# A change to a kernel

A Trainium2 kernel in raw Bass. Each change is traced through the code before it is run; then its result is given, and at the end why.

## The inputs

From the reference program:

~~~python
D_MODEL = 2048
BATCH = 1
SEQ = 256
DEPTH = 2
N_EVEN = (DEPTH + 1) // 2
N_ODD = DEPTH // 2
GLA_HEADS = 4
GLA_DK = 128
GLA_DV = 256
GLA_GATE_RANK = 16
GLA_TAU = 16.0
GLA_CHUNK = 64
DIL_PAIRS = ((128, 1), (512, 4), (2048, 16))
DIL_GROUPS = len(DIL_PAIRS)
DIL_HEADS = 4
DIL_HEAD_DIM = 128
DIL_BLOCK = 128
MLSTM_HEADS = 4
MLSTM_DQK = 128
MLSTM_DV = 256
MLSTM_CONV = 4
MLSTM_CHUNK = 64
MLA_HEADS = 8
MLA_Q_RANK = 512
MLA_KV_RANK = 512
MLA_NOPE = 128
MLA_ROPE = 64
MLA_DV = 128
ROPE_THETA = 10000.0
ATTN_BLOCK = 128
FFN_HIDDEN = -((-8 * D_MODEL) // (3 * 256)) * 256
DEEPNORM_ALPHA = (2.0 * DEPTH) ** 0.25
DEEPNORM_BETA = (8.0 * DEPTH) ** -0.25
GLA_QK_W = GLA_HEADS * GLA_DK
GLA_V_W = GLA_HEADS * GLA_DV
DIL_W = DIL_GROUPS * DIL_HEADS * DIL_HEAD_DIM
EVEN_SPLITS = (GLA_QK_W, GLA_QK_W, GLA_V_W, GLA_GATE_RANK, GLA_V_W, DIL_W, DIL_W, DIL_W)
EVEN_IN = sum(EVEN_SPLITS)
EVEN_OUT = GLA_V_W + DIL_HEADS * DIL_HEAD_DIM
MQK_W = MLSTM_HEADS * MLSTM_DQK
def setup_inputs(seed=0):
    out = dict(first_inputs(seed))
    for name, value in second_inputs(seed + 1).items():
        if name != "x":
            out[name + "_2"] = value
    return out
def setup_inputs(seed=0):
    import zlib
    import numpy as np
    out = dict(_drawn_inputs(seed))
    spreads = {}
    factors = {'even_gla_bg': 6.011,
     'even_gla_norm_g': 8.0,
     'odd_conv_b': 8.0,
     'odd_mlstm_bi': 64.0,
     'odd_mlstm_norm_g': 111.268,
     'odd_mla_qnorm_g': 8.0,
     'odd_mla_kvnorm_g': 8.0,
     'ssm_lam_re_2': 200.0,
     'ssm_lam_im_2': 36.944,
     'ssm_log_dt_2': 42.504,
     'ssm_b_re_2': 51.008,
     'ssm_b_im_2': 51.752,
     'ssm_c_re_2': 50.016,
     'ssm_c_im_2': 51.064,
     'b_glu_2': 2.671,
     'na_rpb_2': 2.883}
    for name, (base, spread) in spreads.items():
        noise = np.random.default_rng([zlib.crc32(name.encode()), seed]).standard_normal(out[name].shape)
        drawn = base * np.exp(spread * noise) if base else spread * noise
        out[name] = __import__('jax').numpy.asarray(drawn.astype(out[name].dtype))
    for name, factor in factors.items():
        out[name] = (out[name] * factor).astype(out[name].dtype)
    return out
~~~

## The kernel

This version passes the check below. Parts that the changes do not touch are left out, as marked.

~~~python
from collections import Counter
from contextlib import ExitStack, contextmanager
import math
import numpy as np
import concourse.bass as bass
from concourse import mybir
F32 = mybir.dt.float32
F32R = mybir.dt.float32r
I32 = mybir.dt.int32
ACT = mybir.ActivationFunctionType
ALU = mybir.AluOpType
AX_X = mybir.AxisListType.X
P = 128
TOK = 256
TT = TOK // P
D = 2048
KT_D = D // P
BLK = 512
UNIT = 1024
RAW_SLOTS = 8
SPLIT_SLOTS = 4
CHUNK = 64
NEG = -1e30
# ... lines 24 to 30 left out
ALPHA = 4.0 ** 0.25
EVEN_N = 7696
ODD_N = 4168
# ... lines 34 to 36 left out
class Count:
# ... lines 38 to 41 left out
        self.end = 0
    def until(self, unit):
        return self.now("unit", unit - self.n["unit"])
    def freed(self, block):
        v = block // 2 + 1
        return v if self.i is None else v + self.i * (self.per["block"] // 2)
    def now(self, name, add=0, each=1, times=1):
        v = times * ((self.n[name] + add) // each)
        if self.i is None or not self.per.get(name):
            return v
        return v + self.i * (times * self.per[name] // each)
    @contextmanager
    def loop(self, eng, trips, per):
        start = Counter(self.n)
        with eng.Fori(0, trips) as i:
            self.i, self.per = i, per
            yield i
            self.i, self.per = None, {}
        for name in list(self.n):
            done = self.n[name] - start[name]
            assert done == per.get(name, 0), (name, done, per)
            self.n[name] += done * (trips - 1)
        self.end += per["unit"] * (trips - 1)
def units_of(kts, cols):
    most = max(1, UNIT // cols)
    n = -(-kts // most)
    size = -(-kts // n)
    return [(k, min(size, kts - k)) for k in range(0, kts, size)]
def build(nc, A, out, upto=99):
    ctx = ExitStack()
    base = -(-nc.sbuf_base // 64) * 64
    ctx.enter_context(nc.sbuf_tensor("all_sbuf", [P, (nc.sbuf_usable_end - base) // 4 - 16], F32))
    def at(name, word, shape, dt=F32):
        assert base + 4 * (word + int(np.prod(shape[1:]))) <= nc.sbuf_usable_end, name
        return nc.alloc_sbuf_tensor_at(name, shape, dt, offset=base + 4 * word)
    def sem(name):
        return ctx.enter_context(nc.semaphore(name))
    raw = at("weights_raw", 0, [P, RAW_SLOTS, UNIT])
    w_hi = at("weights_hi", 8192, [P, SPLIT_SLOTS, UNIT], F32R)
    w_lo = at("weights_lo", 12288, [P, SPLIT_SLOTS, UNIT], F32R)
    x = at("x", 16384, [P, TT, D])
    SCR = 20480
    aT_hi = at("act_hi", SCR, [P, KT_D, TOK], F32R)
    aT_lo = at("act_lo", SCR + 4096, [P, KT_D, TOK], F32R)
# ... lines 86 to 93 left out
    def scr(off, shape, dt=F32):
        n_view[0] += 1
        assert off + int(np.prod(shape[1:])) <= 12288
        return at(f"scratch_{n_view[0]}", SCR + off, shape, dt)
    def big(off, shape, dt=F32):
        n_view[0] += 1
        assert BIG + off + int(np.prod(shape[1:])) <= BIG_END
        return at(f"big_{n_view[0]}", BIG + off, shape, dt)
    psum = ctx.enter_context(nc.psum_tensor("psum", [P, 8, BLK], F32))
# ... lines 103 to 106 left out
    lo_ready = sem("lo_ready")
    w_used = sem("w_used")
    acc_free = [sem("acc_free0"), sem("acc_free1")]
# ... lines 110 to 124 left out
    def ready(name):
        if name not in named:
            named[name] = sem(name)
        return named[name]
    def unit_load(sp, c, src, cols):
        u = c.n["unit"]
        slot = u % RAW_SLOTS
        nk = src.shape[1]
        if u >= RAW_SLOTS:
            sp.wait_ge(lo_ready, c.now("unit", 1 - RAW_SLOTS))
        sp.dma_start(raw[:, slot, :nk * cols].rearrange("p (k n) -> p k n", n=cols), src).then_inc(landed[slot], 16)
        c.n["unit"] += 1
    def block_load(sp, c, w, row0, kts, col0, cols):
        for k, nk in units_of(kts, cols):
            src = w[bass.ds(row0 + k * P, nk * P), bass.ds(col0, cols)]
            unit_load(sp, c, src.rearrange("(k p) n -> p k n", p=P), cols)
    def unit_hi(act, c, size):
        u = c.n["unit"]
        act.wait_ge(landed[u % RAW_SLOTS], c.now("unit", RAW_SLOTS, RAW_SLOTS, 16))
        if u >= SPLIT_SLOTS:
            act.wait_ge(w_used, c.now("unit", 1 - SPLIT_SLOTS))
        nc.scalar.copy(w_hi[:, u % SPLIT_SLOTS, :size], raw[:, u % RAW_SLOTS, :size]).then_inc(hi_ready, 1)
        c.n["unit"] += 1
    def unit_lo(dve, c, size):
        u = c.n["unit"]
        dve.wait_ge(hi_ready, c.now("unit", 1))
        nc.vector.tensor_tensor(w_lo[:, u % SPLIT_SLOTS, :size], raw[:, u % RAW_SLOTS, :size],
                                w_hi[:, u % SPLIT_SLOTS, :size].bitcast(F32), ALU.subtract).then_inc(lo_ready, 1)
        c.n["unit"] += 1
    def block_split(one, eng, c, kts, cols, between=None):
        us = units_of(kts, cols)
        for j, (_, nk) in enumerate(us):
            if between is not None and j == (len(us) + 1) // 2:
                between()
                between = None
            one(eng, c, nk * cols)
        c.end = c.n["unit"]
        c.n["block"] += 1
        if between is not None:
            between()
    def block_mm(pe, c, kts, cols, hi, lo, k0=0):
        b = c.n["block"]
        pair = b % 2
        if b >= 2:
            pe.wait_ge(acc_free[pair], c.freed(b - 2))
        for k, nk in units_of(kts, cols):
            s = c.n["unit"] % SPLIT_SLOTS
            pe.wait_ge(lo_ready, c.now("unit", 1))
            for j in range(nk):
                wh = w_hi[:, s, j * cols:(j + 1) * cols]
                wl = w_lo[:, s, j * cols:(j + 1) * cols]
                for m in range(TT):
                    ah = hi[:, k0 + k + j, m * P:(m + 1) * P]
                    al = lo[:, k0 + k + j, m * P:(m + 1) * P]
                    o = psum[:, 2 * pair + m, :cols]
                    nc.tensor.matmul(o, ah, wh, start=(k + j == 0), stop=False)
                    nc.tensor.matmul(o, ah, wl, start=False, stop=False)
                    last = nc.tensor.matmul(o, al, wh, start=False, stop=(k + j == kts - 1))
# ... lines 183 to 188 stand in the diff
        for m in range(TT):
            last = do(m, dst(m), psum[:, 2 * pair + m, :])
        last.then_inc(acc_free[pair], 1)
    def wait_blocks(eng, c):
        b = c.n["block"]
        eng.wait_ge(acc_free[0], (b + 1) // 2)
        eng.wait_ge(acc_free[1], b // 2)
    def turn(pe, c, srcs):
        t = c.n["turn"]
        if t >= 2:
            pe.wait_ge(turn_free[t % 2], c.now("turn", 0, 2))
        at_col = 0
        for src in srcs:
            p, w = src.shape
            last = nc.tensor.transpose(psum[:w, 4 + t % 2, at_col:at_col + p], src, ident[:p, :p])
            at_col += p
        last.then_inc(turned, 1)
        c.n["turn"] += 1
    def turn_take_hi(act, c, dst):
        act.wait_ge(turned, c.now("turn", 1))
        t = c.n["turn"]
        nc.scalar.copy(dst, psum[:, 4 + t % 2, :]).then_inc(turn_hi, 1)
        c.n["turn"] += 1
        c.n["split_turn"] += 1
    def turn_take_lo(dve, c, dst, hi):
        dve.wait_ge(turn_hi, c.now("split_turn", 1))
        t = c.n["turn"]
        nc.vector.tensor_tensor(dst, psum[:, 4 + t % 2, :], hi.bitcast(F32), ALU.subtract).then_inc(turn_free[t % 2], 1)
        c.n["turn"] += 1
        c.n["split_turn"] += 1
    def turn_take(eng, c, mine, dst, scale=None):
        t = c.n["turn"]
        if t % 2 == mine:
            w, n = dst.shape[0], int(np.prod(dst.shape[1:]))
            eng.wait_ge(turned, t + 1)
            src = psum[:w, 4 + t % 2, :n]
            if mine == 0:
                ins = nc.scalar.activation(dst, src, ACT.Copy, scale=scale or 1.0)
            elif scale is None:
                ins = nc.vector.tensor_copy(dst, src)
            else:
                ins = nc.vector.tensor_scalar(dst, src, scale, None, ALU.mult)
            ins.then_inc(turn_free[t % 2], 1)
        c.n["turn"] += 1
    def wait_turns(eng, c):
        t = c.n["turn"]
        eng.wait_ge(turn_free[0], c.now("turn", 1, 2))
        if t >= 2 or t == 2:
            eng.wait_ge(turn_free[1], c.now("turn", 0, 2))
# ... lines 238 to 250 left out
        for _ in range(LEAD_EARLY):
            one(eng, c, UNIT)
    def lead_split(one, eng, c, take, prepare=None):
# ... lines 254 to 263 left out
        c.end = c.n["unit"]
# ... lines 265 to 270 left out
    def lead_mm(pe, c, src, quarter, before):
# ... lines 272 to 278 left out
        pair = b % 2
        pe.wait_ge(acc_free[pair], c.freed(b - 2))
        for u in range(LEAD):
# ... lines 282 to 286 left out
            for j in range(2):
                wh, wl = (w[:, s, j * BLK:(j + 1) * BLK] for w in (w_hi, w_lo))
                for m in range(TT):
                    ah, al = (a[:, 2 * u + j, m * P:(m + 1) * P] for a in (aT_hi, aT_lo))
# ... lines 291 to 303 left out
    def act_link(c, ins):
        c.n["act_step"] += 1
        ins.then_inc(act_step, 1)
        nc.scalar.wait_ge(act_step, c.now("act_step"))
# ... lines 308 to 327 left out
    def att_order(items, ahead, first, then, last, also=None, also_last=True):
# ... lines 329 to 377 left out
    def att_act(act, c, items):
        n0, slots = c.n["att"], items[0]["slots"]
        def exp(j):
# ... lines 381 to 385 left out
            nc.scalar.activation(it["pb"][:, j % slots, :it["cols"]], it["sc"][:, j % slots, :it["cols"]], ACT.Exp,
                                 bias=it["stat"][:, 0, s], accum_out=it["stat"][:, 1, s]).then_inc(att_exped, 1)
        def take(j):
# ... lines 389 to 392 left out
            nc.scalar.copy(it["pt"][:, n % 2, :it["cols"]], turned_of(it, n)[:, :it["cols"]]).then_inc(att_pt, 1)
        att_order(items, slots - 1, exp, None, take)
        c.n["att"] += len(items)
    def att_dve(dve, c, items, also=None):
        n0, slots = c.n["att"], items[0]["slots"]
        def scale(j):
# ... lines 399 to 405 left out
            if it["mask"] is None:
                nc.vector.tensor_scalar(sc, flat, it["scale"], None, ALU.mult).then_inc(att_scaled, 1)
# ... lines 408 to 422 left out
    proj_e = big(0, [P, TT, EVEN_N])
    dil_o = big(15392, [P, TT, 512])
    wg2 = big(16416, [16, 512])
    dil_mask = big(16928, [P, 1152])
    gla_bg = big(18080, [P, 4])
    gla_g = big(18088, [P, 256])
    chunk_pred = big(20048, [P, P], I32)
    restart = big(19024, [P, 1024])
    G_Q, G_K, G_V, G_G, G_R, D_Q, D_K, D_V = 0, 512, 1024, 2048, 2064, 3088, 4624, 6160
    ln_vec = [[big(10784, [P, D]), big(12832, [P, D])]] * 3 + [[big(10240, [P, D]), big(12288, [P, D])]]
    eps = smalls[:, 0:1]
    one = smalls[:, 1:2]
# ... lines 435 to 438 left out
    shift = smalls[:, 10:12]
    sumsq = smalls[:, 16:24]
    mem_sq = smalls[:, 116:118]
    mem_rs = smalls[:, 118:120]
    rms = smalls[:, 24:32]
# ... lines 444 to 460 stand in the diff
    def att(sc, pb, pt, stat, parts, v, mask, scale, out, cols, lean=False):
        return {"sc": sc, "pb": pb, "pt": pt, "stat": stat, "parts": parts, "v": v, "mask": mask, "scale": scale,
                "out": out, "cols": cols, "slots": sc.shape[1], "wide": sc.shape[2] > 256, "lean": lean}
    def dil_items():
        items = []
        for h in range(4):
            for m in range(TT):
                nk = P * (m + 1)
# ... lines 469 to 477 left out
    proj_o = big(0, [P, TT, ODD_N])
    M_Q, M_K, M_V, M_I, M_F, M_O, L_Q, L_KV, L_KR = 0, 512, 1024, 2048, 2052, 2056, 3080, 3592, 4104
    qb = big(8336, [P, TT, 1536])
    kvb = big(11408, [P, TT, 2048])
# ... lines 482 to 493 left out
    restart_o = big(19312, [4, 256])
    ang = big(19568, [P, 4, 64])
    lqT = scr(0, [P, 8, TOK])
    lkT = scr(2048, [P, 8, TOK])
    lqr = scr(4096, [64, 8, TOK])
# ... lines 499 to 504 stand in the diff
            for m in range(TT):
                nk = P * (m + 1)
                q = slice(m * P, (m + 1) * P)
                parts = [(0, [(lqT[:, h, q], lkT[:, h, :nk]), (lqr[:, h, q], lkr[:, :nk])])]
                vs = [kvb[:, j, 256 * h + 128:256 * h + 256] for j in range(m + 1)]
# ... lines 510 to 538 left out
    kvm = big(8192, [P, TT, 1024])
# ... lines 540 to 542 left out
    bias = big(14336, [P, 16, 256])
# ... lines 544 to 582 left out
    def spare(off, shape, dt=F32):
# ... lines 584 to 618 left out
    def turns_of(E, link, ang_, whole, turn_, tmp=None):
        TS = E.tensor_scalar
# ... lines 621 to 624 left out
    def sin_and_cos_of(E, link, turn_, cos_, spare_, tmp=None):
        TS = E.tensor_scalar
# ... lines 627 to 630 left out
    def ssm_tables(pool, pc):
        G = nc.gpsimd
        TS, TENS = G.tensor_scalar, G.tensor_tensor
        pr = lambda k: par[:, k, :]
        def link(ins):
            pool_link(pc, ins)
# ... lines 637 to 677 left out
    block = ctx.enter_context(nc.Block())
    @block.sync
    def _(sp):
        c = Count()
        for m in range(TT):
            sp.dma_start(x[:, m, :], A["x"][0, m * P:(m + 1) * P, :]).then_inc(ready("x_in"), 16)
        def project(w, pairs, rest, kts=KT_D):
            block_load(sp, c, w, 0, kts, 0, BLK)
            if pairs:
                with c.loop(sp, pairs, {"unit": 16}) as i:
                    for j in range(2):
                        block_load(sp, c, w, 0, kts, (2 * i + 1 + j) * BLK, BLK)
            for col, cols in rest:
                block_load(sp, c, w, 0, kts, col, cols)
        def hidden(which):
            w1, w2, n, cols, kts = ffn(which)
            def step(ch, first=False):
                for col in cols(ch):
                    block_load(sp, c, w1, 0, KT_D, col, BLK)
                if not first:
                    for j in range(4):
                        block_load(sp, c, w2, (ch - 1) * kts * P, kts, j * BLK, BLK)
            step(0, True)
            step(1)
            with c.loop(sp, n - 2, {"unit": ffn_body(kts)["unit"]}) as i:
# ... lines 703 to 714 stand in the diff
        if upto >= 4:
            hidden(1)
        if upto >= 5:
            project(A["w_in_2"][0], 3, [(3584, BLK)])
            project(A["w_mem_kv_2"][0], 0, [(BLK, BLK)])
            project(A["w_glu_2"][0], 0, [], 4)
# ... lines 721 to 723 left out
        for q in range(4):
            sp.wait_ge(ready("x_quarter"), 4 * (min(upto, 6) - 1) + q + 1)
            col = slice(q * BLK, (q + 1) * BLK)
            for m in range(TT):
                sp.dma_start(out[0, m * P:(m + 1) * P, col], x[:, m, col]).then_inc(ready("stored"), 16)
        sp.wait_ge(ready("stored"), 16 * TT * 4)
    @block.gpsimd
    def _(pool):
# ... lines 732 to 736 left out
        pool.dma_start(ident[:], A["c_ident"]).then_inc(ready("ident"), 16)
        for dst, src in ((chunk_pred[:], A["c_chunk_pred"]), (restart[:], A["c_restart"]), (dil_mask[:], A["c_dil_mask"]),
                         (wg2[:], A["even_gla_wg2"][0]), (gla_bg[:], A["l_gla_bg"])):
            pool.dma_start(dst, src).then_inc(ready("even_small"), 16)
        spread(gla_g[:], A["even_gla_norm_g"]).then_inc(ready("even_small"), 16)
        def vectors(n, which, layer):
            name = f"vec{n}"
            spread(ln_vec[n][0][:], A[f"{which}_g"][layer:layer + 1, :]).then_inc(ready(name), 16)
            spread(ln_vec[n][1][:], A[f"{which}_b"][layer:layer + 1, :]).then_inc(ready(name), 16)
# ... lines 746 to 750 left out
        if upto >= 3:
            for dst, src in ((conv_w[:], A["l_conv_w"]), (conv_b[:], A["l_conv_b"]), (gate_b[:], A["l_gate_b"]),
                             (inv_freq[:], A["c_inv_freq"]), (mla_mask[:], A["c_mla_mask"]),
                             (pos_i[:], A["l_pos"]), (restart_o[:], A["c_restart"][0:4, 0:256])):
                pool.dma_start(dst, src).then_inc(ready("odd_small"), 16)
            spread(mln_g[:], A["odd_mlstm_norm_g"]).then_inc(ready("odd_small"), 16)
            spread(qn_g[:], A["odd_mla_qnorm_g"]).then_inc(ready("odd_small"), 16)
            spread(kvn_g[:], A["odd_mla_kvnorm_g"]).then_inc(ready("odd_small"), 16)
# ... lines 759 to 763 left out
        if upto >= 5:
            for m in range(TT):
                pool.dma_start(mem_x[:, m, :], A["mem_2"][0, m * P:(m + 1) * P, :]).then_inc(ready("mem_in"), 16)
# ... lines 767 to 774 left out
            pool.dma_start(bias[:], A["l_bias"]).then_inc(ready("bias_in"), 16)
            spread(b_glu[:], A["b_glu_2"]).then_inc(ready("ssm_small"), 16)
            spread(ssm_d[:], A["l_ssm_d"]).then_inc(ready("ssm_small"), 16)
            pool.wait_ge(ready("heads_turned"), 1)
            pool.dma_start(cmat[:], A["l_c"]).then_inc(ready("ssm_c_in"), 16)
            def wave_of(i):
# ... lines 781 to 791 left out
                nc.gpsimd.tensor_tensor(wave[:, i % 3, :, :], t1[:], t2[:], ALU.add).then_inc(ready("ssm_wave"), 1)
# ... lines 793 to 799 left out
            for j, name in enumerate(("out_norm_na_2", "out_norm_ssm_2", "out_norm_mem_2")):
                lo = (0, 1024, 1536)[j]
                spread(gain_a[:, lo:lo + (1024, 512, 512)[j]], A[name]).then_inc(ready("out_norms"), 16)
            spread(gain_b[:], A["norm_mix_post_2"]).then_inc(ready("mix_post_g"), 16)
            pool.wait_ge(ready("mix_turned"), 1)
            spread(mlp_g[0][:], A["norm_mlp_pre_2"]).then_inc(ready("mlp_pre_g"), 16)
            spread(mlp_g[1][:], A["norm_mlp_post_2"]).then_inc(ready("mlp_post_g"), 16)
    @block.scalar
    def _(act):
        c = Count()
        A_ = nc.scalar.activation
        act.wait_ge(ready("consts"), 4)
        def copy_out(col, dst, cols=BLK):
            end, b = c.end, c.n["block"] - 1
            def go():
                evac(act, c, end, b, lambda m: dst[:, m, bass.ds(col, cols)],
                     lambda m, o, s: nc.scalar.copy(o, s[:, :cols]))
            return go
        def project(dst, pairs, rest, kts=KT_D, led=False):
            if not led:
                block_split(unit_hi, act, c, kts, BLK)
            last, width = 0, BLK
            if pairs:
                with c.loop(act, pairs, {"unit": 16, "block": 2}) as i:
                    for j in range(2):
                        block_split(unit_hi, act, c, kts, BLK, copy_out((2 * i + j) * BLK, dst))
                last = 2 * pairs * BLK
# ... lines 827 to 833 stand in the diff
        def layer_norm(n):
            if upto > n:
                lead_early(unit_hi, act, c)
            act.wait_ge(ready("ln_stats"), n)
            A_(rstd, mean_var[:, :, 1], ACT.Sqrt, bias=eps).then_inc(ready("ln_std"), 1)
            if upto > n and n < 4:
                lead_hi(act, c)
        def square_quarter(src, q, away=dump):
            for m in range(TT):
                col = slice(q * BLK, (q + 1) * BLK)
# ... lines 844 to 854 left out
        def hidden(which):
            w1, w2, n, cols, kts = ffn(which)
            r, h = ft_r[which // 2], ft_h[which // 2]
            def take_block(end, b, col, before):
                if which < 2:
                    if before is not None:
                        act.wait_ge(acc_free[before % 2], c.freed(before))
                    evac(act, c, end, b, lambda m: r[:, m, :], lambda m, o, s: A_(o, s, ACT.Silu))
                else:
                    if c.n["hidden_h"]:
                        act.wait_ge(ready("hidden_h"), c.now("hidden_h"))
                    evac(act, c, end, b, lambda m: r[:, m, :], lambda m, o, s: A_(o, s, ACT.Relu))
                    act.wait_ge(acc_free[b % 2], c.freed(b))
# ... lines 868 to 899 left out
            between = None
            for j in range(4):
                block_split(unit_hi, act, c, kts, BLK, between)
                between = squares_of_out(c.n["block"] - 1, j)
            between()
        def squares_of_out(b, j):
            def go():
                act.wait_ge(acc_free[b % 2], c.freed(b))
                square_quarter(acc_y, j)
            return go
# ... lines 910 to 936 stand in the diff
            h, m = j // 2, j % 2
            act.wait_ge(ready("gla_o"), j + 1)
            act_link(c, nc.scalar.copy(g_o[:, m, h * 256:(h + 1) * 256], psum[:, 4 + j % 2, :256]))
            A_(gsq[:], g_o[:, m, h * 256:(h + 1) * 256], ACT.Square, accum_out=sumsq[:, j:j + 1]).then_inc(ready("gla_o_out"), 1)
            act.wait_ge(ready("gla_o_out"), j + 1)
        root(rms[:], sumsq[:], eps6, 1 / 256).then_inc(ready("gla_rms"), 1)
        A_(proj_e[:, :, G_R:G_R + 1024], proj_e[:, :, G_R:G_R + 1024], ACT.Silu).then_inc(ready("gla_rms"), 1)
        for s in range(0, 12, 2):
            turn_take(act, c, 0, dqT[:, s:s + 2, :])
        for s in range(0, 12, 2):
            turn_take(act, c, 0, dkT[:, s:s + 2, :])
        att_act(act, c, dil_items())
        take_act_hi(act, c, aT_hi, 12)
        blocks_only(4, 12)
        layer_norm(1)
        if upto >= 2:
# ... lines 953 to 959 stand in the diff
                    k = 2 * m + j
                    A_(rope_t[:, 0:2, :].rearrange("p a b -> p (a b)"), proj_o[:, m, col:col + 512], ACT.Square,
                       accum_out=sumsq[:, k:k + 1]).then_inc(ready("mla_sq"), 1)
                    act.wait_ge(ready("mla_sq"), k + 1)
            root(rms[:, 0:4], sumsq[:, 0:4], eps6, 1 / 512).then_inc(ready("mla_rms"), 1)
            act.wait_ge(ready("rope_ang"), 1)
# ... lines 966 to 973 stand in the diff
                turn_take(act, c, 0, lkT[:, h:h + 2, :])
            for h in range(0, 8, 2):
                turn_take(act, c, 0, lqr[:, h:h + 2, :])
            turn_take(act, c, 0, lkr[:])
            att_act(act, c, mla_items())
# ... lines 979 to 985 left out
            A_(rows[:, R_B, :], rows[:, R_B, :], ACT.Ln, bias=one[0:4, :]).then_inc(ready("ml_soft"), 1)
# ... lines 987 to 992 left out
            A_(s_old, s_old, ACT.Exp).then_inc(ready("ml_exps"), 1)
# ... lines 994 to 998 left out
            for j in range(8):
# ... lines 1000 to 1003 left out
                A_(eT[:, j % 2, :], psum[:, 2 + j % 2, 0:P], ACT.Exp, scale=-1.0,
                   bias=col6[:, m, h:h + 1]).then_inc(ready("ml_e"), 1)
            act.wait_ge(ready("ml_stats"), 1)
            root(ml_rs[:], ml_mv[:, :, 1], eps).then_inc(ready("ml_std"), 1)
            A_(proj_o[:, :, M_O:M_O + 1024], proj_o[:, :, M_O:M_O + 1024], ACT.Sigmoid).then_inc(ready("ml_std"), 1)
# ... lines 1009 to 1011 left out
        if upto >= 4:
            hidden(1)
            if upto >= 5:
# ... lines 1015 to 1019 left out
                A_(par[:, 2, :], par[:, 2, :], ACT.Exp).then_inc(ready("ssm_dt"), 1)
            layer_norm(4)
        if upto >= 5:
            rms_of_x(4, 1)
            def lam_bar():
# ... lines 1025 to 1027 left out
                A_(par[:, 10, :], par[:, 3, :], ACT.Exp).then_inc(ready("ssm_lam"), 1)
            def fine_turns():
                act.wait_ge(ready("ssm_ph"), 1)
                A_(eb[:, 0, :, :], ph[1][:], ACT.Sin, scale=TWO_PI)
                A_(eb[:, 1, :, :], ph[0][:], ACT.Sin, scale=TWO_PI).then_inc(ready("ssm_tab"), 1)
            def coarse_turns():
# ... lines 1034 to 1037 left out
                A_(fa[:, :, 3, :], ph[1][:], ACT.Sin, scale=TWO_PI).then_inc(ready("ssm_tab"), 1)
            def step(out_, tables):
                def go():
                    if out_ is not None:
                        out_()
                    if tables is not None:
                        tables()
                return go
            out_ = copy_out(0, proj_s)
            for j, tables in enumerate((lam_bar, None, None, fine_turns, None, coarse_turns, None), 1):
                block_split(unit_hi, act, c, KT_D, BLK, step(out_, tables))
# ... lines 1049 to 1055 stand in the diff
                turn_take(act, c, 0, nkT[:, h:h + 2, :])
            for h in range(0, 4, 2):
                turn_take(act, c, 0, mqT[:, h:h + 2, :])
            for h in range(0, 4, 2):
                turn_take(act, c, 0, mkT[:, h:h + 2, :])
            for q in range(0, 4, 2):
# ... lines 1062 to 1080 left out
            def out_and_squares(j):
                out_, b = copy_out(j * BLK, acc_y), c.n["block"] - 1
                def go():
                    out_()
                    act.wait_ge(acc_free[b % 2], c.freed(b))
                    square_quarter(acc_y, j, pre)
                return go
            between = None
            for j in range(4):
                block_split(unit_hi, act, c, KT_D, BLK, between)
                between = out_and_squares(j)
# ... lines 1092 to 1100 left out
    def _(dve):
        c = Count()
        V = nc.vector
        TS, STT, TENS = V.tensor_scalar, V.scalar_tensor_tensor, V.tensor_tensor
        def link(ins):
            dve_link(c, ins)
        def project(pairs, rest, kts=KT_D, led=False):
            if not led:
                block_split(unit_lo, dve, c, kts, BLK)
            if pairs:
                with c.loop(dve, pairs, {"unit": 16, "block": 2}):
                    for _ in range(2):
                        block_split(unit_lo, dve, c, kts, BLK)
            for _, cols in rest:
                block_split(unit_lo, dve, c, kts, cols)
        def add_out(end, b, dst, j, scale=None):
# ... lines 1117 to 1121 left out
        def with_stats(add, b, j):
            def go():
                add()
                dve.wait_ge(acc_free[b % 2], c.freed(b))
                for m in range(TT):
                    last = V.bn_stats(stats[:, m, :, :].rearrange("p c s -> p (c s)")[:, 6 * j:6 * j + 6],
                                      x[:, m, j * BLK:(j + 1) * BLK])
                last.then_inc(ready("ln_cols"), 1)
            return go
        def residual(kts, n):
            out_ = None
            for j in range(4):
                block_split(unit_lo, dve, c, kts, BLK, out_)
                b = c.n["block"] - 1
                out_ = with_stats(add_out(c.end, b, x, j, ALPHA), b, j)
# ... lines 1137 to 1139 left out
        def layer_norm(n):
# ... lines 1141 to 1147 left out
            def prepare(q):
                col = slice(q * BLK, (q + 1) * BLK)
# ... lines 1150 to 1170 left out
        def normed_lead(k, g, g_ready):
            row_rms(k)
            dve.wait_ge(ready(g_ready), 16)
            def prepare(q):
                col = slice(q * BLK, (q + 1) * BLK)
# ... lines 1176 to 1180 left out
        def add_normed(k, g, g_ready):
            row_rms(k)
            dve.wait_ge(ready(g_ready), 16)
            for q in range(4):
                col = slice(q * BLK, (q + 1) * BLK)
# ... lines 1186 to 1190 left out
        def hidden(which):
            w1, w2, n, cols, kts = ffn(which)
            r, h = ft_r[which // 2], ft_h[which // 2]
            dst = x if which < 2 else acc_y
            tail = slice(3 * BLK, 4 * BLK)
            if which < 2:
                dve.wait_ge(turn_free[0], c.now("turn", 1, 2))
                dve.wait_ge(turn_free[1], c.now("turn", 0, 2))
# ... lines 1199 to 1202 left out
            def take_second(end, b):
                dve.wait_ge(acc_free[(b - 1) % 2], c.freed(b - 1))
# ... lines 1205 to 1210 left out
            def step(ch, before, first_outs):
# ... lines 1212 to 1220 left out
                out_ = (lambda: take_second(end1, start + 1)) if which < 2 else None
                for j in range(4):
                    block_split(unit_lo, dve, c, kts, BLK, out_)
                    e, b = c.end, c.n["block"] - 1
                    out_ = first_out(e, b, j) if first_outs and j < 3 else add_out(e, b, dst, j)
# ... lines 1226 to 1228 left out
            end, b = c.end, c.n["block"] - 1
            with c.loop(dve, n - 2, ffn_body(kts) | {"dve_step": 0}):
                step(2, add_out(end, b, dst, 3), False)
            end, b = c.end, c.n["block"] - 1
            add_out(end, b, dst, 3)()
            take_act_lo(dve, c, hT_hi, hT_lo, kts)
            out_ = None
            for j in range(4):
                block_split(unit_lo, dve, c, kts, BLK, out_)
                b = c.n["block"] - 1
                out_ = add_out(c.end, b, dst, j)
                if which < 2:
                    out_ = with_stats(out_, b, j)
            if which < 2 and upto > 2 * which + 2:
# ... lines 1243 to 1261 stand in the diff
        dve.wait_ge(ready("gla_ke"), 1)
        STT(out=gq[:].rearrange("p h t -> p (h t)"), in0=gq[:].rearrange("p h t -> p (h t)"), scalar=P ** -0.5, in1=ge[:],
            op0=ALU.mult, op1=ALU.mult)
        V.memset(gsT[:], 0.0)
        TENS(gk[:].rearrange("p h t -> p (h t)"), gk[:].rearrange("p h t -> p (h t)"), gla_a[:], ALU.mult).then_inc(ready("gla_qk"), 1)
        dve.wait_ge(ready("gla_qk"), 1)
# ... lines 1268 to 1280 left out
        for j in range(8):
# ... lines 1282 to 1284 left out
            V.copy_predicated(gsT[:, j % 2, :], chunk_pred[:], psum[:, 6 + j % 2, :P]).then_inc(ready("gla_sm"), 1)
# ... lines 1286 to 1293 left out
        TENS(sumsq[:, 0:1], sumsq[:, 1:2], sumsq[:, 2:3], ALU.add).then_inc(ready("gla_done"), 1)
        for s in range(0, 12, 2):
            turn_take(dve, c, 1, dqT[:, s:s + 2, :])
        for s in range(0, 12, 2):
            turn_take(dve, c, 1, dkT[:, s:s + 2, :])
        att_dve(dve, c, dil_items())
        take_act_lo(dve, c, aT_hi, aT_lo, 12)
        residual(12, 1)
        layer_norm(1)
        if upto >= 2:
# ... lines 1304 to 1310 stand in the diff
                last = TS(ang[:, 0, 32 * m:32 * m + 32], inv_freq[:], pos_f[:, m:m + 1], None, ALU.mult)
            link(last)
            turns_of(V, link, ang[:, 0, :], ang[:, 2, :], ang[:, 0, :])
            sin_and_cos_of(V, link, ang[:, 0, :], ang[:, 1, :], ang[:, 2, :]).then_inc(ready("rope_ang"), 1)
            dve.wait_ge(ready("mla_rms"), 1)
            link(V.reciprocal(rms[:, 0:4], rms[:, 0:4]))
# ... lines 1317 to 1601 left out
    def _(pe):
        c = Count()
        MM = nc.tensor.matmul
        def project(pairs, rest, kts=KT_D, k0=0, led=False):
            if not led:
                wait_turns(pe, c)
                block_mm(pe, c, kts, BLK, aT_hi, aT_lo, k0)
            if pairs:
                with c.loop(pe, pairs, {"unit": 16, "block": 2}):
                    for _ in range(2):
                        block_mm(pe, c, kts, BLK, aT_hi, aT_lo, k0)
            for _, cols in rest:
                block_mm(pe, c, kts, cols, aT_hi, aT_lo, k0)
        def hidden(which):
            w1, w2, n, cols, kts = ffn(which)
            h = ft_h[which // 2]
            def turn_hidden(second, times):
                if which < 2:
                    pe.wait_ge(acc_free[second % 2], c.freed(second))
# ... lines 1621 to 1623 left out
            def step(second, times):
# ... lines 1625 to 1628 left out
                if second is not None:
                    pe.wait_ge(turn_free[0], c.now("turn", 1, 2))
                    pe.wait_ge(turn_free[1], c.now("turn", 0, 2))
# ... lines 1632 to 1641 left out
        def heads(src, col, n, w=P, step=P):
            for h in range(0, n, 2):
                turn(pe, c, [src[:, m, col + (h + j) * step:col + (h + j) * step + w] for j in range(2) for m in range(TT)])
        def of_x(m, k):
            return x[:, m, k * P:(k + 1) * P]
        def of_pre(m, k):
            return pre[:, m, k * P:(k + 1) * P]
# ... lines 1649 to 1664 stand in the diff
        wait_turns(pe, c)
        def half(n):
            return slice(64 * (n % 2), 64 * (n % 2) + 64)
        for h in range(4):
            if h >= 2:
                pe.wait_ge(ready("gla_state"), h - 1)
# ... lines 1671 to 1704 left out
        def mixed_e(m, k):
            if k < 8:
                return proj_e[:, m, G_R + k * P:G_R + (k + 1) * P]
            return dil_o[:, m, (k - 8) * P:(k - 7) * P]
        turn_act(pe, c, mixed_e, 12)
        project(0, [(0, BLK)] * 3, 12)
        if upto >= 2:
            lead_mm(pe, c, of_x, ready("x_quarter"), 0)
# ... lines 1713 to 1719 stand in the diff
            project(0, [(0, BLK)] * 3, 4, 4)
            pe.wait_ge(ready("roped"), 1)
            heads(qb, 0, 8, P, 192)
            heads(kvb, 0, 8, P, 256)
            heads(qb, P, 8, 64, 192)
            turn(pe, c, [proj_o[:, m, L_KR:L_KR + 64] for m in range(TT)])
# ... lines 1726 to 1747 left out
            def ml_scores(j):
# ... lines 1749 to 1755 left out
                MM(o[:, 256:384], qk[:, 4 + h, t], qk[:, h, t], start=True, stop=True).then_inc(ready("ml_s"), 1)
# ... lines 1757 to 1846 left out
def tables():
# ... lines 1848 to 1852 left out
    restart = np.tile((np.arange(1024) % CHUNK != 0).astype(f), (P, 1))
# ... lines 1854 to 1868 left out
def laid_out(a):
# ... lines 1870 to 1879 left out
    r, col = t // 64, t % 64
# ... lines 1881 to 1884 left out
    bias = np.where(inside[None], a["na_rpb_2"][0][:, dr, dc], f(NEG))
# ... lines 1886 to 1917 left out
~~~

## The check

Each version is built for the chip and then run in the instruction-level simulator with its race detector on. The run must end, and the outputs must be finite and agree with the reference within bounds. A version can fail by a data race, a semaphore race, a deadlock, NaN or inf, wrong values, a read of memory that it has not written, or a refusal by the build. The simulator fills memory that was never written with NaN and refuses most reads of bytes that still belong to an earlier tile.

## Change 1, to the kernel above

~~~diff
--- before.py
+++ after.py
@@ -183,6 +183,28 @@
             last.then_inc(w_used, 1)
             c.n["unit"] += 1
         c.n["block"] += 1
+    def narrow_mm(pe, c, cols):
+        pair = c.n["block"] % 2
+        pe.wait_ge(acc_free[pair], c.freed(c.n["block"] - 2))
+        o = psum[:cols, 2 * pair, :TOK]
+        for k, nk in units_of(KT_D, cols):
+            s = c.n["unit"] % SPLIT_SLOTS
+            pe.wait_ge(lo_ready, c.now("unit", 1))
+            for j in range(nk):
+                wh, wl = (w[:, s, j * cols:(j + 1) * cols] for w in (w_hi, w_lo))
+                ah, al = aT_hi[:, k + j, :], aT_lo[:, k + j, :]
+                nc.tensor.matmul(o, wh, ah, start=(k + j == 0), stop=False)
+                nc.tensor.matmul(o, wl, ah, start=False, stop=False)
+                last = nc.tensor.matmul(o, wh, al, start=False, stop=(k + j == KT_D - 1))
+            last.then_inc(w_used, 1)
+            c.n["unit"] += 1
+        c.n["block"] += 1
+    def narrow_out(act, c, dst):
+        end, pair, cols = c.end, (c.n["block"] - 1) % 2, dst.shape[0]
+        def go():
+            act.wait_ge(w_used, end)
+            nc.scalar.copy(dst, psum[:cols, 2 * pair, :TOK]).then_inc(acc_free[pair], 1)
+        return go
     def evac(eng, c, end, block, dst, do):
         eng.wait_ge(w_used, c.until(end))
         pair = block % 2
@@ -444,17 +466,19 @@
     stats = smalls[:, 32:80].rearrange("p (m c s) -> p m c s", m=2, s=6)
     gq = scr(0, [P, 4, TOK])
     gk = scr(1024, [P, 4, TOK])
-    gke = scr(2048, [P, 1024])
-    gb = scr(3072, [P, 1024])
-    ge = scr(4096, [P, 1024])
-    gkt = scr(5120, [P, TT, 512])
-    gla_a = scr(6144, [P, 1024])
-    gst = scr(7168, [P, 4, 3, 256])
-    gsT = scr(10240, [P, 2, P])
-    g1T = scr(10496, [16, TOK])
-    gdec = scr(10752, [P, 16])
-    g_o = scr(2048, [P, TT, 1024])
-    gsq = scr(10768, [P, 256])
+    gkt = scr(2048, [P, TT, 512])
+    gst = scr(3072, [P, 4, 3, 256])
+    gsT = scr(6144, [P, 2, P])
+    gsq = scr(6400, [P, 256])
+    gb = scr(8192, [P, 1024])
+    gke = scr(9216, [P, 1024])
+    ge = scr(10240, [P, 1024])
+    gla_a = scr(11264, [P, 1024])
+    g1T = big(15392, [16, TOK])
+    gdec = big(15648, [P, 16])
+    g_o = scr(8192, [P, TT, 1024])
+    GATE_AT = G_G // BLK
+    LAST5 = [G_R + BLK * j for j in range(6, 11)]
     dqT = scr(0, [P, 12, TOK])
     dkT = scr(3072, [P, 12, TOK])
     d_sc, d_pb, d_pt, d_stat = att_buf(6144, 2, 768)
@@ -499,6 +523,7 @@
     lkr = scr(6144, [64, TOK])
     l_sc, l_pb, l_pt, l_stat = att_buf(6400)
     rope_t = scr(11024, [P, 4, 256])
+    tail_T = scr(10752, [72, TOK])
     def mla_items():
         items = []
         for h in range(8):
@@ -703,12 +728,18 @@
                 step(i + 2)
             for j in range(4):
                 block_load(sp, c, w2, (n - 1) * kts * P, kts, j * BLK, BLK)
-        project(A["even_w_in"][0], 7, [(7680, 16)])
+        w = A["even_w_in"][0]
+        project(w, 0, [(BLK * j, BLK) for j in range(1, GATE_AT)] + [(G_G, 16)])
+        with c.loop(sp, 3, {"unit": 16}) as i:
+            for j in range(2):
+                block_load(sp, c, w, 0, KT_D, (2 * i + j) * BLK + G_R, BLK)
+        for col in LAST5:
+            block_load(sp, c, w, 0, KT_D, col, BLK)
         project(A["even_w_o"][0], 0, [(BLK * j, BLK) for j in range(1, 4)], 12)
         if upto >= 2:
             hidden(0)
         if upto >= 3:
-            project(A["odd_w_in"][0], 3, [(3584, BLK), (4096, 72)])
+            project(A["odd_w_in"][0], 3, [(4096, 72), (3584, BLK)])
             project(A["odd_mla_wuq"][0], 0, [(BLK * j, BLK) for j in range(1, 3)], 4)
             project(A["odd_mla_wukv"][0], 0, [(BLK * j, BLK) for j in range(1, 4)], 4)
             project(A["odd_w_o"][0], 0, [(BLK * j, BLK) for j in range(1, 4)])
@@ -827,7 +858,7 @@
             for col, cols in rest:
                 block_split(unit_hi, act, c, kts, cols, copy_out(last, dst, width))
                 last, width = col, cols
-            copy_out(last, dst, width)()
+            return copy_out(last, dst, width)
         def blocks_only(n, kts):
             for _ in range(n):
                 block_split(unit_hi, act, c, kts, BLK)
@@ -910,27 +941,45 @@
         def root(dst, src, eps_, scale=1.0):
             return A_(dst, src, ACT.Sqrt, bias=eps_, scale=scale)
         take_act_hi(act, c, aT_hi, KT_D)
-        project(proj_e, 7, [(7680, 16)])
+        out_ = project(proj_e, 0, [(BLK * j, BLK) for j in range(1, GATE_AT)])
+        block_split(unit_hi, act, c, KT_D, 16, out_)
+        out_ = narrow_out(act, c, g1T[:])
+        block_split(unit_hi, act, c, KT_D, BLK, out_)
+        out_ = copy_out(G_R, proj_e)
+        block_split(unit_hi, act, c, KT_D, BLK, out_)
+        with c.loop(act, 2, {"unit": 16, "block": 2}) as i:
+            for j in range(2):
+                block_split(unit_hi, act, c, KT_D, BLK, copy_out((2 * i + j + 1) * BLK + G_R, proj_e))
+        out_ = copy_out(G_R + 5 * BLK, proj_e)
+        def gate_soft():
+            act.wait_ge(ready("gla_z"), 1)
+            for h in range(4):
+                last = A_(gla_a[:, h * TOK:(h + 1) * TOK], psum[:, 6 + h // 2, (h % 2) * TOK:(h % 2 + 1) * TOK],
+                          ACT.Identity, bias=gla_bg[:, h:h + 1])
+            act_link(c, last)
+            act_link(c, A_(ge[:], gla_a[:], ACT.Abs))
+            act_link(c, A_(ge[:], ge[:], ACT.Exp, scale=-1.0))
+            A_(ge[:], ge[:], ACT.Ln, bias=one).then_inc(ready("gla_soft"), 1)
+        def gate_exps():
+            act.wait_ge(ready("gla_b"), 1)
+            A_(ge[:], gb[:], ACT.Exp, scale=1 / 16).then_inc(ready("gla_e"), 1)
+            A_(gla_a[:], gb[:], ACT.Exp, scale=-1 / 16).then_inc(ready("gla_e"), 1)
+            A_(gdec[:], gb[:].rearrange("p (n l) -> p n l", l=CHUNK)[:, :, CHUNK - 1], ACT.Exp, scale=1 / 16).then_inc(ready("gla_e"), 1)
+        def gate_to_end():
+            act.wait_ge(ready("gla_end"), 1)
+            A_(gke[:], gke[:], ACT.Exp, scale=1 / 16).then_inc(ready("gla_e"), 1)
+        for col, gate in zip(LAST5, (gate_soft, gate_exps, gate_to_end, None, None)):
+            def between(out_=out_, gate=gate):
+                out_()
+                if gate is not None:
+                    gate()
+            block_split(unit_hi, act, c, KT_D, BLK, between)
+            out_ = copy_out(col, proj_e)
+        out_()
         for j in range(2):
             turn_take(act, c, 0, gq[:, 2 * j:2 * j + 2, :])
         for j in range(2):
             turn_take(act, c, 0, gk[:, 2 * j:2 * j + 2, :])
-        turn_take(act, c, 0, g1T[:])
-        act.wait_ge(ready("gla_z"), 1)
-        act.wait_ge(ready("even_small"), 16 * 6)
-        for h in range(4):
-            last = A_(gla_a[:, h * TOK:(h + 1) * TOK], psum[:, h // 2, (h % 2) * TOK:(h % 2 + 1) * TOK], ACT.Identity,
-                      bias=gla_bg[:, h:h + 1])
-        act_link(c, last)
-        act_link(c, A_(ge[:], gla_a[:], ACT.Abs))
-        act_link(c, A_(ge[:], ge[:], ACT.Exp, scale=-1.0))
-        A_(ge[:], ge[:], ACT.Ln, bias=one).then_inc(ready("gla_soft"), 1)
-        act.wait_ge(ready("gla_b"), 1)
-        A_(ge[:], gb[:], ACT.Exp, scale=1 / 16).then_inc(ready("gla_e"), 1)
-        A_(gla_a[:], gb[:], ACT.Exp, scale=-1 / 16).then_inc(ready("gla_e"), 1)
-        A_(gdec[:], gb[:].rearrange("p (n l) -> p n l", l=CHUNK)[:, :, CHUNK - 1], ACT.Exp, scale=1 / 16).then_inc(ready("gla_e"), 1)
-        act.wait_ge(ready("gla_end"), 1)
-        A_(gke[:], gke[:], ACT.Exp, scale=1 / 16).then_inc(ready("gla_e"), 1)
         for m in range(TT):
             turn_take(act, c, 0, gkt[:, m, :])
         for j in range(8):
@@ -953,7 +1002,11 @@
             hidden(0)
             layer_norm(2)
         if upto >= 3:
-            project(proj_o, 3, [(3584, BLK), (4096, 72)], led=True)
+            out_ = project(proj_o, 3, [], led=True)
+            block_split(unit_hi, act, c, KT_D, 72, out_)
+            block_split(unit_hi, act, c, KT_D, BLK, narrow_out(act, c, tail_T[:]))
+            copy_out(3584, proj_o)()
+            turn_take(act, c, 0, proj_o[:, :, 4096:4168])
             wait_blocks(act, c)
             for m in range(TT):
                 for j, col in enumerate((L_Q, L_KV)):
@@ -966,8 +1019,8 @@
             A_(rope_cs[:].rearrange("p a m r -> p (a m r)"), ang[:, 0:2, :].rearrange("p a r -> p (a r)"),
                ACT.Sin).then_inc(ready("rope_cs"), 1)
             take_act_hi(act, c, aT_hi, 8)
-            project(qb, 0, [(BLK * j, BLK) for j in range(1, 3)], 4)
-            project(kvb, 0, [(BLK * j, BLK) for j in range(1, 4)], 4)
+            project(qb, 0, [(BLK * j, BLK) for j in range(1, 3)], 4)()
+            project(kvb, 0, [(BLK * j, BLK) for j in range(1, 4)], 4)()
             for h in range(0, 8, 2):
                 turn_take(act, c, 0, lqT[:, h:h + 2, :])
             for h in range(0, 8, 2):
@@ -1049,7 +1102,7 @@
                 out_ = copy_out(j * BLK, proj_s)
             out_()
             take_act_hi(act, c, aT_hi, KT_D)
-            project(kvm, 0, [(BLK, BLK)])
+            project(kvm, 0, [(BLK, BLK)])()
             for h in range(0, 8, 2):
                 turn_take(act, c, 0, nqT[:, h:h + 2, :], P ** -0.5)
             for h in range(0, 8, 2):
@@ -1243,19 +1296,27 @@
                 lead_early(unit_lo, dve, c)
             out_()
         take_act_lo(dve, c, aT_hi, aT_lo, KT_D)
-        project(7, [(7680, 16)])
+        project(0, [(BLK * j, BLK) for j in range(1, GATE_AT)] + [(G_G, 16)])
+        block_split(unit_lo, dve, c, KT_D, BLK)
+        block_split(unit_lo, dve, c, KT_D, BLK)
+        with c.loop(dve, 2, {"unit": 16, "block": 2}):
+            for _ in range(2):
+                block_split(unit_lo, dve, c, KT_D, BLK)
+        def gate_sums():
+            dve.wait_ge(ready("gla_soft"), 1)
+            link(STT(out=gla_a[:], in0=gla_a[:], scalar=0.0, in1=ge[:], op0=ALU.min, op1=ALU.subtract))
+            V.tensor_tensor_scan(gb[:], restart[:], gla_a[:], 0.0, ALU.mult, ALU.add).then_inc(ready("gla_b"), 1)
+        def gate_to_end():
+            dve.wait_ge(ready("gla_b"), 1)
+            by_chunk = gb[:].rearrange("p (n l) -> p n l", l=CHUNK)
+            TENS(gke[:].rearrange("p (n l) -> p n l", l=CHUNK), by_chunk[:, :, CHUNK - 1:].broadcast_to([P, 16, CHUNK]),
+                 by_chunk, ALU.subtract).then_inc(ready("gla_end"), 1)
+        for gate in (None, gate_sums, gate_to_end, None, None):
+            block_split(unit_lo, dve, c, KT_D, BLK, gate)
         for j in range(2):
             turn_take(dve, c, 1, gq[:, 2 * j:2 * j + 2, :])
         for j in range(2):
             turn_take(dve, c, 1, gk[:, 2 * j:2 * j + 2, :])
-        turn_take(dve, c, 1, g1T[:])
-        dve.wait_ge(ready("gla_soft"), 1)
-        link(STT(out=gla_a[:], in0=gla_a[:], scalar=0.0, in1=ge[:], op0=ALU.min, op1=ALU.subtract))
-        V.tensor_tensor_scan(gb[:], restart[:], gla_a[:], 0.0, ALU.mult, ALU.add).then_inc(ready("gla_b"), 1)
-        dve.wait_ge(ready("gla_b"), 1)
-        by_chunk = gb[:].rearrange("p (n l) -> p n l", l=CHUNK)
-        TENS(gke[:].rearrange("p (n l) -> p n l", l=CHUNK), by_chunk[:, :, CHUNK - 1:].broadcast_to([P, 16, CHUNK]),
-             by_chunk, ALU.subtract).then_inc(ready("gla_end"), 1)
         dve.wait_ge(ready("gla_e"), 4)
         wait_turns(dve, c)
         TENS(gke[:], gke[:], gk[:].rearrange("p h t -> p (h t)"), ALU.mult).then_inc(ready("gla_ke"), 1)
@@ -1304,7 +1365,8 @@
             hidden(0)
             layer_norm(2)
         if upto >= 3:
-            project(3, [(3584, BLK), (4096, 72)], led=True)
+            project(3, [(4096, 72), (3584, BLK)], led=True)
+            turn_take(dve, c, 1, proj_o[:, :, 4096:4168])
             dve.wait_ge(ready("odd_small"), 16 * 10)
             link(V.tensor_copy(pos_f[:], pos_i[:]))
             for m in range(TT):
@@ -1649,16 +1711,24 @@
         pe.wait_ge(ready("ident"), 16)
         pe.wait_ge(ready("x_in"), 16 * TT)
         turn_act(pe, c, lambda m, k: x[:, m, k * P:(k + 1) * P], KT_D)
-        project(7, [(7680, 16)])
+        project(0, [(0, BLK)] * (GATE_AT - 1))
+        narrow_mm(pe, c, 16)
+        block_mm(pe, c, KT_D, BLK, aT_hi, aT_lo)
+        block_mm(pe, c, KT_D, BLK, aT_hi, aT_lo)
+        with c.loop(pe, 2, {"unit": 16, "block": 2}):
+            for _ in range(2):
+                block_mm(pe, c, KT_D, BLK, aT_hi, aT_lo)
+        pe.wait_ge(ready("even_small"), 16 * 6)
+        pe.wait_ge(acc_free[GATE_AT % 2], GATE_AT // 2 + 1)
+        for h in range(4):
+            last = MM(psum[:, 6 + h // 2, (h % 2) * TOK:(h % 2 + 1) * TOK], wg2[:, h * P:(h + 1) * P], g1T[:],
+                      start=True, stop=True)
+        last.then_inc(ready("gla_z"), 1)
+        for _ in LAST5:
+            block_mm(pe, c, KT_D, BLK, aT_hi, aT_lo)
         wait_blocks(pe, c)
         heads(proj_e, G_Q, 4)
         heads(proj_e, G_K, 4)
-        turn(pe, c, [proj_e[:, m, G_G:G_G + 16] for m in range(TT)])
-        wait_turns(pe, c)
-        pe.wait_ge(ready("even_small"), 16 * 6)
-        for h in range(4):
-            last = MM(psum[:, h // 2, (h % 2) * TOK:(h % 2 + 1) * TOK], wg2[:, h * P:(h + 1) * P], g1T[:], start=True, stop=True)
-        last.then_inc(ready("gla_z"), 1)
         pe.wait_ge(ready("gla_ke"), 1)
         for m in range(TT):
             turn(pe, c, [gke[:, h * TOK + m * P:h * TOK + (m + 1) * P] for h in range(4)])
@@ -1713,7 +1783,11 @@
             hidden(0)
         if upto >= 3:
             lead_mm(pe, c, of_x, ready("x_quarter"), 4)
-            project(3, [(3584, BLK), (4096, 72)], led=True)
+            project(3, [], led=True)
+            narrow_mm(pe, c, 72)
+            block_mm(pe, c, KT_D, BLK, aT_hi, aT_lo)
+            pe.wait_ge(acc_free[c.n["block"] % 2], c.freed(c.n["block"] - 2))
+            turn(pe, c, [tail_T[:, m * P:(m + 1) * P] for m in range(TT)])
             pe.wait_ge(ready("mla_normed"), 1)
             turn_act(pe, c, lambda m, k: proj_o[:, m, L_Q + k * P:L_Q + (k + 1) * P], 8)
             project(0, [(0, BLK)] * 2, 4)
~~~

### Trace

1. Hunks in order.
   - `narrow_mm`/`narrow_out`: transposed product into `psum[:cols, 2*pair, :256]`, using `w_used` and `acc_free`.
   - Scratch map: `gkt`, `gst`, `gsT`, `gsq` fall below 8192; `gb`, `gke`, `ge`, `gla_a` take 8192 to 12288; `g1T`, `gdec` go to `big(15392)`; `g_o` to 8192. New `tail_T` at 10752.
   - Sync: new column order for `even_w_in`, `odd_w_in`.
   - Scalar: `project` returns its last copy instead of calling it; gate work moves into the last five blocks; tail turn added.
   - Vector: the same gate move; tail turn counted.
   - Tensor: gate matmul to banks 6 and 7, the `g1T` turn removed, `tail_T` turn added.

2. Columns and counts, even part. `GATE_AT` = 4. Blocks 0 to 3 cover 0..2048, block 4 is 16 wide at 2048, and 11 blocks from 2064 end at 2064+5632 = 7696. Sync does 6 in its loop and 5 from `LAST5`. Scalar, Vector and Tensor do 2+4+5 = 11. `units_of(16,16)` is one unit of 256, so units total 15*8+1 = 121 and blocks total 16, both as before. Do loops starting at unit 33 (sync) or 49 break slots? Each trip adds 16, a multiple of 8 and 4, so the slots repeat. The `per` asserts see unit 16 and block 2.

3. Copies in the scalar loop. At i=0, j=0, `copy_out((1)*BLK+G_R)` captures block 6, which is G_R+512. At j=1 it captures block 7 with offset 2. At i=1 offsets 3 and 4 go to blocks 8 and 9. After the loop `G_R + 5*BLK` is block 10, and `LAST5` starts at offset 6 for block 11. The columns match.

4. Handshake of block 4. Tensor has pair 0 and waits for `acc_free[0]` >= freed(2) = 2. Scalar's unit 32 waits for `w_used` >= 29, then copies block 3 after the single unit. In block 5, units 33..36 are split (unit 36 needs `w_used` 33, which is block 4 done), then `narrow_out` waits for 33 and frees pair 0. Tensor block 5 needs block 3 freed, already issued; block 6 needs `acc_free[0]` >= 3. No cycle. Loop trip 0, block 7: freed(5) = 3 on `acc_free[1]`, which blocks 1, 3, 5 give.

5. Arithmetic of `narrow_mm`. `lhsT` = `wh` [128,16], moving `ah` [128,256], output [16,256], equal to (A W)^T. The three products are wh·ah, wl·ah, wh·al, the same set as in `block_mm`. One start clears the written quadrants of that bank; nothing else is open there. The 256 fp32 columns fit a bank.

6. Gate matmul. `acc_free[0]` >= 4//2+1 = 3 proves `g1T` written; `even_small` 96 proves `wg2`. Two start/stop groups share bank 6 at disjoint columns, each a single matmul, so cleared bits harm nothing. The turns use banks 4, 5 and the blocks 0 to 3, so 6 and 7 are free. Scalar lost its own `even_small` wait. Does `gla_bg` stay ordered? The tensor wait precedes `gla_z`, and scalar waits for `gla_z`; Vector's `restart` follows through `gla_soft`.

7. Gate chain across three engines. Scalar block 11, after 4 units: copy block 10, wait `gla_z`; tensor issues it before block 11, needing nothing of block 11. Vector block 12 mid waits `gla_soft`, already given. Scalar block 12 mid waits `gla_b`, which Vector issues after its fourth lo of block 12; those four hi are done. Block 13 repeats this with `gla_end`. No cycle. `ge` and `gla_a` are rewritten by scalar only after `gla_b`, which follows both Vector reads.

8. Memory. aT occupies scratch 0 to 8192, so the gate buffers at 8192..12288 are clear of live activations. `gq`, `gk` (0..2048) are written only after `turned`, whose transposes follow all block matmuls; TensorE matmuls complete in program order. `gkt`, `gst`, `gsT` come after `gla_ke`. `g_o` covers exactly `gb` and `gke`, as the old layout did. `proj_e` ends at 2*7696 = 15392. `g1T` 15392..15648 and `gdec` to 15664 lie in `dil_o`, an attention output. The last read of `gdec` is in left-out lines, before attention by its use in the state update. `dkT` now covers `gst`; its writes follow the transposes of dilated keys, and tensor reads of `gst` precede them.

9. Turn parity. Turns before: 8+2+2+1+2. Now the 1 is gone on all three engines. `turn` waits t//2 and `wait_turns` (t+1)//2 and t//2, valid at either parity; printed takes test `t % 2`. After the tail turn the count equals the old one.

10. Odd part. Blocks: lead, 6 in the loop, 72 wide, then 3584. `units_of(16,72)` gives 8+8, 576 elements. `project(proj_o, 3, [])` returns the copy for 3072, run inside the 72 block; `narrow_out` is evaluated after it, giving end and pair of that block. Tensor ends at relative n = 9 and waits freed(n-2), the narrow block, with equal parity. The transpose takes [72,128] with `ident[:72,:72]` to [128,72] at columns 0 and 72; `turn_take` reads 144 columns into `proj_o[:, :, 4096:4168]`, m outermost on both sides. The 2-D source with 3-D destination is the form `gq` already uses, though here the destination is strided.

11. Same-engine read. The squares over L_KV read 3592..4104, including 4096..4104 that a turn copy wrote; `wait_blocks` does not cover `turn_free`. Is it stale? With t = 26+6+8+22+8 = 70 (assuming 2 turns for each of 11 chunks), scalar writes it. The first square (k=0) reads 3080..3592 only, and `act.wait_ge(ready("mla_sq"), k + 1)` follows it. ScalarE is strict FIFO, so that completion covers the earlier copy before k=1 reads. Vector reads L_KR after `mla_rms`. Covered.

12. Deferred copy. The printed `project` calls for `qb`, `kvb`, `kvm` got `()`. The even part runs `out_` as a between; the odd part passes it. Any call in left-out lines is not visible. `tail_T` 10752..11008 ends below `rope_t` 11024; later writes there follow the turn.

13. Weighing: no printed fault survives. The riskiest access is the scalar square over columns 4096..4104, closed by the `mla_sq` wait after k=0; next is `gst` under `dkT`, partly in left-out lines. The forecast is a pass, with a race the main alternative.

Verdict before the run: it passes the check (chance of passing: 82 in 100).

### Result

The version passed the check.

## Why change 1 passed

A near version deadlocked:

~~~text
DeadlockException: Deadlock detected!
simulate(): machine quiescent with 29 timeline(s) still parked — deadlock:
  core 0 I-12430: parked on SemWait { wait: SyncWait { sync_type: semaphore, id: 212, ant_name: Some("roped"), wait_mode: sem_ge_imm, wait_value: Some(1), wait_reg: None }, receive_overhead_ns: 12 }
  core 0 I-2012: parked on SemWait { wait: SyncWait { sync_type: semaphore, id: 137, ant_name: Some("ml_done"), wait_mode: sem_ge_imm, wait_value: Some(1), wait_reg: None }, receive_overhead_ns: 8 }
[cut]
~~~

From that version to this one (the hunks that bear on the fault; 12 others are left out):

~~~diff
--- before.py
+++ after.py
@@ -980,5 +1021,5 @@
             take_act_hi(act, c, aT_hi, 8)
             project(qb, 0, [(BLK * j, BLK) for j in range(1, 3)], 4)()
-            project(kvb, 0, [(BLK * j, BLK) for j in range(1, 4)], 4)
+            project(kvb, 0, [(BLK * j, BLK) for j in range(1, 4)], 4)()
             for h in range(0, 8, 2):
                 turn_take(act, c, 0, lqT[:, h:h + 2, :])
~~~

The change makes the scalar engine's `project` end in `return copy_out(last, dst, width)`, where the kernel before ran `copy_out(last, dst, width)()`. `copy_out` only builds `go`. The wait on `w_used`, the copy out of PSUM and the increment of `acc_free[pair]` happen only when the result is called. Each caller must therefore call it or hand it on as a `between`.

The easiest place to miss is `project(kvb, 0, [(BLK * j, BLK) for j in range(1, 4)], 4)()`. This version has the final `()`; the near version did not. There the fourth `kvb` block was multiplied but never copied or freed, so one `acc_free` increment was missing.

The near run ended with a wait on `roped` >= 1 and one on `ml_done` >= 1. The tensor queue waits for `roped` straight after these products, before `heads(qb, 0, 8, P, 192)`. The increment of `roped` stands in left-out lines; it likely sits behind a wait for all blocks to be freed. The message is cut after two of 29 parked timelines, and the printed lines name neither engine nor the missing `acc_free`.

The near version differed in 12 further hunks that are not printed here; the printed lines of the message name nothing from the gate part. The rule comes from the code: a block is freed only when its returned copy is called.

The trace in hindsight. The forecast was right. Step 12 decided it: it checked that the `qb`, `kvb` and `kvm` calls "got `()`" and that the even and odd parts hand their returned copies on. That is exactly what the near version lacked for `kvb`. Recounted: 121 units, 16 even blocks, `acc_free[0]` >= 3 for the gate, 576 elements in a narrow unit, and `tail_T` at 10752 to 11008 all hold. Step 11's 70 turns assumes "2 turns for each of 11 chunks", and step 8's `gst` under `dkT` rests partly on left-out lines. The pass settles both doubts for the simulator only; a chip was not run. Step 13 ranked the square over columns 4096 to 4104 as riskiest and did not mention the call marks.

To carry over. When a helper that used to run its last copy now returns it, check every caller for the call or the hand-over, because an uncalled copy also withholds the semaphore increment that frees its PSUM pair.
